# Two hybrid decoder layers mixing attention, mLSTM, gated delta rule, feed-forward

A Trainium2 kernel in Tile, and a series of changes to it. Each change is traced through the code, then its result is given.

Activations are kept transposed as `[P, KT, T]` tiles from the `big` tag, which has eleven slots, and scratch comes from the `sp` tags. `weights` loads each chunk on the sync queue and splits it into F32R high and low parts; `proj` and `proj_tok` add three products per 128-row slice and output half into a `pm` tile, and most other matmuls use the five `pq` slots. ScalarE runs the table functions with manual order edges in `act`, VectorE and GpSimd do the elementwise work, and TensorE does matmuls and transposes. Tile tracks the reads and writes of each tile, places the semaphores and passes a slot on when its readers are done. The phases run in code order: window attention with mLSTM, cross-attention, feed-forward, gated delta rule, and a last causal attention with log-sigmoid weights.

## The inputs

The reference program's inputs, by name, type and shape:

~~~text
x: float32 [1, 256, 1024]
mem: float32 [1, 256, 1024]
norm_mix_g: float32 [1, 1024]
w_in: float32 [1, 1024, 2824]
b_gate_if: float32 [1, 8]
conv_qk_w: float32 [1, 4, 1024]
conv_qk_b: float32 [1, 1024]
attn_sinks: float32 [1, 8]
w_out: float32 [1, 1024, 1024]
norm_xattn_g: float32 [1, 1024]
norm_mem_g: float32 [1, 1024]
wq_x: float32 [1, 1024, 1024]
wkv_x: float32 [1, 1024, 2048]
wo_x: float32 [1, 1024, 1024]
norm_ffn_g: float32 [1, 1024]
w_up: float32 [1, 1024, 5632]
conv_ffn_w: float32 [1, 3, 2816]
conv_ffn_b: float32 [1, 2816]
w_down: float32 [1, 2816, 1024]
norm_final_g: float32 [1024]
c_2: float32 [1, 1024]
norm_g_2: float32 [2, 1024]
w_ada_2: float32 [2, 1024, 3072]
b_ada_2: float32 [2, 3072]
w_in_a_2: float32 [1, 1024, 4112]
conv_w_a_2: float32 [1, 4, 3072]
a_log_a_2: float32 [1, 8]
dt_bias_a_2: float32 [1, 8]
o_gain_a_2: float32 [1, 128]
w_out_a_2: float32 [1, 1024, 1024]
kv_norm_g_2: float32 [1024]
w_ada_kv_2: float32 [1024, 2048]
b_ada_kv_2: float32 [2048]
w_kv_2: float32 [1024, 2048]
k_gain_2: float32 [64]
w_in_b_2: float32 [1, 1024, 2048]
q_gain_b_2: float32 [1, 64]
w_out_b_2: float32 [1, 1024, 1024]
~~~

## The kernel

This version passes the check below.

~~~python
import math
from contextlib import ExitStack
import numpy as np
import concourse.bass as bass
import concourse.tile as tile
from concourse import mybir
from concourse._compat import with_exitstack
F32 = mybir.dt.float32
F32R = mybir.dt.float32r
BF16 = mybir.dt.bfloat16
AF = mybir.ActivationFunctionType
ALU = mybir.AluOpType
AX = mybir.AxisListType
PSUM = bass.MemoryType.PSUM
P = 128
T = 256
D = 1024
KT = 8
DFF = 2816
EPS = 1e-6
NEG = -1e30
def _chunks(w, cols=256):
    k, n = w.shape
    return np.ascontiguousarray(
        w.reshape(k // P, P, n // cols, cols).transpose(2, 1, 0, 3))
def _cols(v):
    return v.reshape(-1, P).T
_VEC = {}
def _layout(inp):
    a = {}
    i = {k: np.asarray(v) for k, v in inp.items()}
    a["xT"] = np.ascontiguousarray(i["x"][0].T.reshape(KT, P, T).transpose(1, 0, 2))
    a["memT"] = np.ascontiguousarray(i["mem"][0].T.reshape(KT, P, T).transpose(1, 0, 2))
    perm = np.concatenate([np.arange(64) + 64 * h for j in range(4) for h in (j, j + 4)])
    w_in = i["w_in"][0]
    w_main = np.concatenate([w_in[:, :512][:, perm], w_in[:, 512:2816]], axis=1)
    a["w_in"] = _chunks(w_main)
    a["wg_m"] = np.ascontiguousarray(w_in[:, 2816:2824].reshape(KT, P, 8).transpose(1, 0, 2))
    w_out = i["w_out"][0]
    a["w_out"] = _chunks(np.concatenate([w_out[:512][perm], w_out[512:]], axis=0))
    a["wq"] = _chunks(i["wq_x"][0])
    a["wkv"] = _chunks(i["wkv_x"][0])
    a["wo"] = _chunks(i["wo_x"][0])
    up = i["w_up"][0]
    up = np.stack([up[:, :DFF].reshape(D, 22, P), up[:, DFF:].reshape(D, 22, P)], axis=2)
    a["w_up"] = _chunks(np.ascontiguousarray(up.reshape(D, 2 * DFF)))
    a["w_down"] = np.ascontiguousarray(
        i["w_down"][0].reshape(2, 11, P, 8, P).transpose(3, 0, 2, 1, 4).reshape(16, P, 11, P))
    def ada(w):
        n = w.shape[1] // D
        return w.reshape(KT, P, n, D).transpose(2, 0, 1, 3)
    a["w_ada"] = np.ascontiguousarray(np.concatenate(
        [ada(i["w_ada_2"][0]), ada(i["w_ada_kv_2"]), ada(i["w_ada_2"][1])], axis=0))
    w_a = i["w_in_a_2"][0]
    a["w_in_a"] = _chunks(np.ascontiguousarray(w_a[:, :4096]))
    a["wg_a"] = np.ascontiguousarray(w_a[:, 4096:].reshape(KT, P, 16).transpose(1, 0, 2))
    a["w_out_a"] = _chunks(i["w_out_a_2"][0])
    a["w_kv"] = _chunks(i["w_kv_2"])
    a["w_in_b"] = _chunks(i["w_in_b_2"][0])
    a["w_out_b"] = _chunks(i["w_out_b_2"][0])
    vec = []
    pos = 0
    def put(name, arr):
        nonlocal pos
        vec.append(np.asarray(arr, np.float32))
        _VEC[name] = (pos, pos + arr.shape[1])
        pos += arr.shape[1]
    put("g_mix", _cols(i["norm_mix_g"][0]))
    put("g_x", _cols(i["norm_xattn_g"][0]))
    put("g_mem", _cols(i["norm_mem_g"][0]))
    put("g_ffn", _cols(i["norm_ffn_g"][0]))
    put("g_fin", _cols(i["norm_final_g"]))
    put("g_a", _cols(i["norm_g_2"][0]))
    put("g_b", _cols(i["norm_g_2"][1]))
    put("g_kv", _cols(i["kv_norm_g_2"]))
    for t in range(4):
        put(f"cqk{t}", _cols(i["conv_qk_w"][0, t]))
    put("cqkb", _cols(i["conv_qk_b"][0]))
    for t in range(3):
        put(f"cff{t}", _cols(i["conv_ffn_w"][0, t]))
    put("cffb", _cols(i["conv_ffn_b"][0]))
    for t in range(4):
        put(f"ca{t}", _cols(i["conv_w_a_2"][0, t]))
    put("b_ada0", _cols(i["b_ada_2"][0]))
    put("b_adakv", _cols(i["b_ada_kv_2"]))
    put("b_ada1", _cols(i["b_ada_2"][1]))
    put("o_gain", i["o_gain_a_2"][0][:, None])
    put("k_gain", np.tile(i["k_gain_2"], 2)[:, None])
    put("q_gain", np.tile(i["q_gain_b_2"][0], 2)[:, None])
    put("c", _cols(i["c_2"][0]))
    put("sinks", np.tile(i["attn_sinks"][0][None], (P, 1)))
    put("a_log", np.tile(i["a_log_a_2"][0][None], (P, 1)))
    put("dt_b", np.tile(i["dt_bias_a_2"][0][None], (P, 1)))
    bg = np.zeros((P, 2), np.float32)
    bg[:4, 0] = i["b_gate_if"][0, :4]
    bg[:4, 1] = i["b_gate_if"][0, 4:]
    put("b_g", bg)
    a["vec"] = np.ascontiguousarray(np.concatenate(vec, axis=1))
    r = np.arange(P)[:, None]
    c = np.arange(P)[None, :]
    tab = []
    pos2 = 0
    def tput(name, arr):
        nonlocal pos2
        tab.append(np.asarray(arr, np.float32).reshape(P, -1))
        n = tab[-1].shape[1]
        _VEC[name] = (pos2, pos2 + n)
        pos2 += n
    tput("ident", np.eye(P))
    tput("ones", np.ones((P, P)))
    tput("bones", (r // 64 == c // 64))
    own = np.where(r >= c, r - c, 1e32)
    prev = np.where(c > r, r + P - c, 1e32)
    tput("dist", np.concatenate([own, prev, own], axis=1))
    tput("le", np.concatenate([(r <= c), np.ones((P, P))], axis=1))
    tput("gt", (r > c))
    tput("nge", -1.0 * (r >= c))
    tput("nones", -np.ones((P, P)))
    lv = []
    for l in range(7):
        b = 1 << l
        m = ((r // (2 * b)) == (c // (2 * b))) & ((r % (2 * b)) < b) & ((c % (2 * b)) >= b)
        lv.append(m if l == 0 else m.T)
    tput("lev0", lv[0])
    tput("levT", np.concatenate(lv[1:], axis=1))
    ohc = np.zeros((P, 4, 4))
    for h in range(4):
        ohc[:, h, h] = 1.0
    tput("ohc", ohc)
    tput("mgt", np.where(r > c, NEG, 0.0))
    tput("mge", np.where(r >= c, NEG, 0.0))
    a["tab"] = np.ascontiguousarray(np.concatenate(tab, axis=1))
    return a
@with_exitstack
def body(ctx: ExitStack, tc: tile.TileContext, a, out, dbg=None):
    nc = tc.nc
    cp = ctx.enter_context(tc.tile_pool(name="cp", bufs=1))
    wp = ctx.enter_context(tc.tile_pool(name="wp", bufs=3))
    bp = ctx.enter_context(tc.tile_pool(name="bp", bufs=11))
    sp = ctx.enter_context(tc.tile_pool(name="sp", bufs=3))
    pm = ctx.enter_context(tc.tile_pool(name="pm", bufs=3, space=PSUM))
    pq = ctx.enter_context(tc.tile_pool(name="pq", bufs=5, space=PSUM))
    uid = [0]
    def nm(s):
        uid[0] += 1
        return f"{s}{uid[0]}"
    def big(dt=F32, shape=(P, KT, T)):
        return bp.tile(list(shape), dt, tag="big", name=nm("big"))
    def psm():
        return pm.tile([P, 2, T], F32, tag="pm", name=nm("pm"))
    def psq(shape=(P, 512)):
        return pq.tile(list(shape), F32, tag="pq", name=nm("pq"))
    GEN = {256: ("s1", 8), 384: ("s15", 6), 512: ("s2", 5)}
    def sm(shape, tag=None, dt=F32, bufs=1):
        if tag is None:
            tag, bufs = GEN[int(np.prod(shape[1:]))]
        return sp.tile(list(shape), dt, tag=tag, name=nm(tag), bufs=bufs)
    V, S, G, PE = nc.vector, nc.scalar, nc.gpsimd, nc.tensor
    mm = PE.matmul
    SETS = {AF.Exp: "natural_log_exp_and_others", AF.Ln: "natural_log_exp_and_others",
            AF.Silu: "silu_and_others", AF.Sigmoid: "sigmoid_and_others"}
    phase = {"set": None, "load": None, "ops": []}
    NOSYNC = mybir.DependencyInfo(mybir.DependencyClass.NoSync, mybir.DependencyReason.DATA)
    def act(out, in_, func, **kw):
        want = SETS.get(func)
        if want is None:
            return S.activation(out, in_, func, **kw)
        if phase["set"] != want:
            ld = S.preload_act_table_set(want)
            for p in phase["ops"] or ([phase["load"]] if phase["load"] else []):
                tc.add_manual_dep(ld.ins, p.ins.name, NOSYNC, reason="table order")
            phase.update(set=want, load=ld, ops=[])
        i = S.activation(out, in_, func, **kw)
        tc.add_manual_dep(i.ins, phase["load"].ins.name, NOSYNC, reason="table order")
        phase["ops"].append(i)
        return i
    def dump(name, ap):
        if dbg is not None and name in dbg:
            nc.sync.dma_start(out=dbg[name], in_=ap)
    vec = cp.tile(list(a["vec"].shape), F32, name="vec")
    tab = cp.tile(list(a["tab"].shape), F32, name="tab")
    xT = big()
    memT = big()
    nc.sync.dma_start(out=memT, in_=a["memT"])
    nc.scalar.dma_start(out=vec, in_=a["vec"])
    nc.scalar.dma_start(out=tab, in_=a["tab"])
    nc.scalar.dma_start(out=xT, in_=a["xT"])
    def vc(name, j=0):
        s = _VEC[name][0]
        return vec[:, s + j:s + j + 1]
    def vr(name):
        s, e = _VEC[name]
        return vec[:, s:e]
    def tb(name, j=0, n=P):
        s = _VEC[name][0]
        return tab[:, s + j * n:s + (j + 1) * n]
    ident = tb("ident")
    ones = tb("ones")
    onec = ones[:, 0:1]
    mk16 = cp.tile([P, 3, P], BF16, name="mk16")
    V.tensor_copy(mk16[:, 0, :], ident)
    V.tensor_copy(mk16[:, 1, :], tb("mgt"))
    V.tensor_copy(mk16[:, 2, :], tb("mge"))
    tri = cp.tile([P, 2, P], F32R, name="tri")
    V.tensor_copy(tri[:, 0, :], tb("nge"))
    V.tensor_copy(tri[:, 1, :], tb("nones"))
    nge, nones = tri[:, 0, :], tri[:, 1, :]
    id16, mgt16, mge16 = mk16[:, 0, :], mk16[:, 1, :], mk16[:, 2, :]
    def weights(src, kt, n):
        raw = wp.tile([P, kt, n], F32, tag="raw", name=nm("raw"), bufs=3)
        nc.sync.dma_start(out=raw, in_=src)
        h = (kt + 1) // 2
        out = []
        for s in (slice(0, h), slice(h, kt)):
            m = s.stop - s.start
            hi = wp.tile([P, m, n], F32R, tag="whi", name=nm("whi"), bufs=4)
            lo = wp.tile([P, m, n], F32R, tag="wlo", name=nm("wlo"), bufs=4)
            S.activation(hi, raw[:, s, :], AF.Copy)
            V.tensor_tensor(lo, raw[:, s, :], hi.bitcast(F32), op=ALU.subtract)
            out += [(hi[:, k, :], lo[:, k, :]) for k in range(m)]
        return out
    def split(src, hi, lo):
        S.activation(hi, src, AF.Copy)
        V.tensor_tensor(lo, src, hi.bitcast(F32), op=ALU.subtract)
    def proj(src, hh, n=2):
        wt = weights(src, KT, n * P)
        ps = psm()
        for k in range(KT):
            whi, wlo = wt[k]
            for m in range(n):
                ms = slice(m * P, (m + 1) * P)
                mm(ps[:, m, :], lhsT=whi[:, ms], rhs=hh[0][:, k, :],
                   start=(k == 0 and m == 0), stop=False, skip_group_check=True)
                mm(ps[:, m, :], lhsT=whi[:, ms], rhs=hh[1][:, k, :],
                   start=False, stop=False, skip_group_check=True)
                mm(ps[:, m, :], lhsT=wlo[:, ms], rhs=hh[0][:, k, :],
                   start=False, stop=(k == KT - 1), skip_group_check=True)
        return ps
    def proj_tok(src, hh):
        wt = weights(src, KT, T)
        ps = psm()
        for k in range(KT):
            whi, wlo = wt[k]
            for t in range(2):
                q = slice(t * P, (t + 1) * P)
                mm(ps[:, t, :], lhsT=hh[0][:, k, q], rhs=whi,
                   start=(k == 0 and t == 0), stop=False, skip_group_check=True)
                mm(ps[:, t, :], lhsT=hh[0][:, k, q], rhs=wlo,
                   start=False, stop=False, skip_group_check=True)
                mm(ps[:, t, :], lhsT=hh[1][:, k, q], rhs=whi,
                   start=False, stop=(k == KT - 1), skip_group_check=True)
        return ps
    def rstd(ss, n, shape=(P, T), tag=None, bufs=1):
        w = int(np.prod(shape[1:]))
        own = None if w in GEN else "rstd%d" % w
        v, y, t = (sm(shape, own and own + x) for x in "vyt")
        r = sm(shape, tag, bufs=bufs) if tag else v
        V.tensor_scalar(v, ss, 1.0 / n, EPS, op0=ALU.mult, op1=ALU.add)
        act(y, v, AF.Ln)
        act(y, y, AF.Exp, scale=-0.5)
        V.tensor_tensor(t, y, y, op=ALU.mult)
        V.scalar_tensor_tensor(t, t, -0.5, v, op0=ALU.mult, op1=ALU.mult)
        V.scalar_tensor_tensor(r, t, 1.5, y, op0=ALU.add, op1=ALU.mult)
        return r
    def sumsq(x):
        ss = psq((P, T))
        acc = sm((P, T), "ssacc", bufs=2)
        G.tensor_tensor(acc, x[:, 0, :], x[:, 0, :], op=ALU.mult)
        for k in range(1, KT - 2):
            s = sm((P, T))
            G.tensor_tensor(s, x[:, k, :], x[:, k, :], op=ALU.mult)
            G.tensor_tensor(acc, acc, s, op=ALU.add)
        mm(ss, lhsT=ones, rhs=acc, start=True, stop=False)
        for k in (KT - 2, KT - 1):
            s = sm((P, T))
            S.activation(s, x[:, k, :], AF.Square)
            mm(ss, lhsT=ones, rhs=s, start=False, stop=(k == KT - 1))
        return ss
    def gained(x, g):
        hi, lo = big(F32R), big(F32R)
        for k in range(KT):
            t = sm((P, T))
            V.tensor_scalar(t, x[:, k, :], vc(g, k), None, op0=ALU.mult)
            split(t, hi[:, k, :], lo[:, k, :])
        return hi, lo
    def bc2(ap):
        return ap.unsqueeze(1).to_broadcast([P, 2, T])
    def ada_gemv(i, bias):
        acc = sm((P, D), "acc")
        for k in range(KT):
            raw = acc if k == 0 else wp.tile([P, D], F32, tag="araw", name=nm("araw"), bufs=2)
            nc.sync.dma_start(out=raw, in_=a["w_ada"][i, k])
            G.tensor_tensor(raw, raw, cact[:, k:k + 1].to_broadcast([P, D]), op=ALU.mult)
            if k:
                G.tensor_tensor(acc, acc, raw, op=ALU.add)
        o = cp.tile([P, 8], F32, name=nm("mod"))
        for q in range(2):
            pt = psq((P, 4, P))
            for j in range(4):
                PE.transpose(pt[:, j, :], acc[:, (4 * q + j) * P:(4 * q + j + 1) * P], ident)
            V.tensor_reduce(o[:, 4 * q:4 * q + 4], pt, axis=AX.X, op=ALU.add)
        V.tensor_tensor(o, o, bias, op=ALU.add)
        return o
    cact = cp.tile([P, 8], F32, name="cact")
    act(cact, vr("c"), AF.Silu)
    hm = gained(memT, "g_mem")
    ssm = psq((P, T))
    sa = sm((P, T), "ssacc", bufs=2)
    for k in range(KT):
        if k == 0:
            S.activation(sa, memT[:, 0, :], AF.Square)
        else:
            t = sm((P, T))
            S.activation(t, memT[:, k, :], AF.Square)
            V.tensor_tensor(sa, sa, t, op=ALU.add)
    mm(ssm, lhsT=ones, rhs=sa, start=True, stop=True)
    rm = rstd(ssm, D, tag="rs", bufs=2)
    pc = psq((P, 2))
    for t in range(2):
        mm(pc[:, t:t + 1], lhsT=sa[:, t * P:(t + 1) * P], rhs=onec, start=(t == 0), stop=True,
           skip_group_check=True)
    rmc = rstd(pc, D, (P, 2), tag="rmc")
    kxT = big()
    vx = big(F32, (P, 2, D))
    for c in range(4):
        ps = proj(a["wkv"][c], hm)
        V.tensor_tensor(kxT[:, 2 * c:2 * c + 2, :], ps, bc2(rm), op=ALU.mult)
    ssx = sumsq(xT)
    rx = rstd(ssx, D, tag="rs", bufs=2)
    hx = (big(F32R), big(F32R))
    for k in range(KT):
        t = sm((P, T))
        V.scalar_tensor_tensor(t, xT[:, k, :], vc("g_mix", k), rx, op0=ALU.mult, op1=ALU.mult)
        split(t, hx[0][:, k, :], hx[1][:, k, :])
    m1 = big()
    aqT, akT = m1[:, 0:4, :], m1[:, 4, :]
    av = m1[:, 5, :].rearrange("p (t n) -> p t n", t=2)
    mqk = big()
    m2 = big()
    mv = m2[:, 0:4, :].rearrange("p (t c) n -> p t (c n)", t=2)
    sg = m2[:, 4:8, :]
    for c in range(2):
        ps = proj(a["w_in"][c], hx)
        S.activation(aqT[:, 2 * c:2 * c + 2, :], ps, AF.Copy)
    wt = weights(a["w_in"][2], KT, T)
    ps = psm()
    pv = psq((P, 2, P))
    for k in range(KT):
        whi, wlo = wt[k]
        for i, (w, h) in enumerate(((whi, 0), (whi, 1), (wlo, 0))):
            mm(ps[:, 0, :], lhsT=w[:, 0:P], rhs=hx[h][:, k, :],
               start=(k == 0 and i == 0), stop=(k == KT - 1 and i == 2))
        for t in range(2):
            for i, (w, h) in enumerate(((whi, 0), (wlo, 0), (whi, 1))):
                mm(pv[:, t, :], lhsT=hx[h][:, k, t * P:(t + 1) * P], rhs=w[:, P:2 * P],
                   start=(k == 0 and i == 0 and t == 0), stop=(k == KT - 1 and i == 2),
                   skip_group_check=True)
    S.activation(akT, ps[:, 0, :], AF.Copy)
    S.activation(av, pv, AF.Copy)
    gw = cp.tile([P, KT, 8], F32, name="gw")
    nc.scalar.dma_start(out=gw, in_=a["wg_m"])
    gwh = cp.tile([P, KT, 8], F32R, name="gwh")
    gwl = cp.tile([P, KT, 8], F32R, name="gwl")
    split(gw, gwh, gwl)
    def conv(ps, taps, names, j, bias=None, out=None):
        y = sm((P, T)) if out is None else out
        if bias is None:
            S.activation(y, ps, AF.Identity, scale=vc(names + str(taps - 1), j))
        else:
            S.activation(y, ps, AF.Identity, scale=vc(names + str(taps - 1), j), bias=vc(bias, j))
        for s in range(1, taps):
            V.scalar_tensor_tensor(y[:, s:], ps[:, :T - s], vc(names + str(taps - 1 - s), j),
                                   y[:, s:], op0=ALU.mult, op1=ALU.add)
        return y
    for c in range(4):
        ps = proj(a["w_in"][3 + c], hx)
        for m in range(2):
            y = conv(ps[:, m, :], 4, "cqk", 2 * c + m, "cqkb")
            act(mqk[:, 2 * c + m, :], y, AF.Silu)
    for c in range(2):
        ps = proj_tok(a["w_in"][7 + c], hx)
        S.activation(mv[:, :, c * T:(c + 1) * T], ps, AF.Copy)
    for c in range(2):
        ps = proj(a["w_in"][9 + c], hx)
        act(sg[:, 2 * c:2 * c + 2, :], ps, AF.Sigmoid)
    pif = psq((4, 2, T))
    for g in range(2):
        for k in range(KT):
            for i, (w, h) in enumerate(((gwh, 0), (gwh, 1), (gwl, 0))):
                mm(pif[:, g, :], lhsT=w[:, k, g * 4:g * 4 + 4], rhs=hx[h][:, k, :],
                   start=(k == 0 and i == 0), stop=(k == KT - 1 and i == 2))
    rows_ = big()
    gi, gf, ge, gB, gG, gm = (rows_[0:4, i, :] for i in range(6))
    gA, gn, rd = gi, gf, ge
    one4 = ones[0:4, 0:1].to_broadcast([4, T])
    V.tensor_scalar(gi, pif[:, 0, :], vc("b_g", 0)[0:4], None, op0=ALU.add)
    V.tensor_scalar(gf, pif[:, 1, :], vc("b_g", 1)[0:4], None, op0=ALU.add)
    S.activation(ge, gf, AF.Abs)
    act(ge, ge, AF.Exp, scale=-1.0)
    act(ge, ge, AF.Ln, bias=1.0)
    V.scalar_tensor_tensor(ge, gf, 0.0, ge, op0=ALU.min, op1=ALU.subtract)
    V.tensor_tensor_scan(gB, one4, ge, 0.0, op0=ALU.mult, op1=ALU.add)
    V.tensor_tensor(gA, gi, gB, op=ALU.subtract)
    V.tensor_tensor_scan(gG, gA, gA, 0.0, op0=ALU.max, op1=ALU.max)
    V.tensor_tensor(gm, gB, gG, op=ALU.add)
    act(gm, gm, AF.Exp, scale=-1.0)
    V.tensor_scalar(gn, gG, -1.0, None, op0=ALU.mult)
    pac = psq((P, 2, 4))
    for t in range(2):
        PE.transpose(pac[:, t, :], gA[:, t * P:(t + 1) * P], ident[0:4, 0:4])
    acol = sm((P, 2, 4), "acol")
    V.tensor_copy(acol, pac)
    cat = (big(F32R), big(F32R))
    mx = sm((P, 8, 2), "mx")
    nmx = sm((P, 8, 2), "nmx")
    es = sm((P, 8, 2), "es")
    den = sm((P, 8, 2), "den")
    tscs = [big(F32, (P, 4, 384)) for _ in range(2)]
    tsc = [tscs[h // 4][:, h % 4, :] for h in range(8)]
    for h in range(8):
        j, b = h % 4, (h // 4) * 64
        bs = slice(b, b + 64)
        pss = psq((P, 384))
        mm(pss[:, 0:P], lhsT=aqT[bs, j, 0:P], rhs=akT[bs, 0:P], start=True, stop=True)
        mm(pss[:, P:384], lhsT=aqT[bs, j, P:T], rhs=akT[bs, :], start=True, stop=True)
        V.scalar_tensor_tensor(tsc[h], tb("dist", 0, 384), -8.0 * 2.0 ** -(h + 1), pss,
                               op0=ALU.mult, op1=ALU.add)
        V.tensor_reduce(mx[:, h, 0:1], tsc[h][:, 0:P], axis=AX.X, op=ALU.max)
        V.tensor_reduce(mx[:, h, 1:2], tsc[h][:, P:384], axis=AX.X, op=ALU.max)
    sk = vr("sinks").unsqueeze(2).to_broadcast([P, 8, 2])
    V.scalar_tensor_tensor(nmx, mx, 0.125, sk, op0=ALU.mult, op1=ALU.max)
    V.tensor_tensor(es, sk, nmx, op=ALU.subtract)
    V.tensor_scalar(nmx, nmx, -1.0, None, op0=ALU.mult)
    act(es, es, AF.Exp)
    for h in range(8):
        for n, q in ((0, slice(0, P)), (1, slice(P, 384))):
            act(tsc[h][:, q], tsc[h][:, q], AF.Exp, scale=0.125,
                         bias=nmx[:, h, n:n + 1], accum_out=den[:, h, n:n + 1])
    V.tensor_tensor(den, den, es, op=ALU.add)
    V.reciprocal(den, den)
    pos = {}
    for h in [0, 4, 1, 5, 2, 6, 3, 7]:
        j, b = h % 4, (h // 4) * 64
        bs = slice(b, b + 64)
        for n, q in ((0, slice(0, P)), (1, slice(P, 384))):
            V.tensor_scalar(tsc[h][:, q], tsc[h][:, q], den[:, h, n:n + 1], None, op0=ALU.mult)
        pt = psq((P, 384))
        for q in range(3):
            PE.transpose(pt[:, q * P:(q + 1) * P], tsc[h][:, q * P:(q + 1) * P], ident)
        pT = sm((P, 384))
        S.activation(pT, pt, AF.Copy)
        if b == 0:
            pos[j] = psq((P, T))
        po = pos[j]
        mm(po[bs, :], lhsT=av[:, 0, bs], rhs=pT[:, 0:T], start=True, stop=False)
        mm(po[bs, P:T], lhsT=av[:, 1, bs], rhs=pT[:, T:384], start=False, stop=True)
        if b:
            split(po, cat[0][:, j, :], cat[1][:, j, :])
    def onehot(h):
        o = sm((16, P), "oh", bufs=3)
        G.tensor_copy(o, ident[0:16, h:h + 1].to_broadcast([16, P]))
        return o
    pd = psq((4, T))
    for h in range(4):
        pe = psq((P, 384))
        oh = onehot(h)[0:4]
        mm(pe[:, 0:T], lhsT=oh, rhs=gn, start=True, stop=False, skip_group_check=True)
        mm(pe[:, T:384], lhsT=oh, rhs=gn[:, P:T], start=False, stop=False, skip_group_check=True)
        mm(pe[:, 0:P], lhsT=id16, rhs=mgt16, start=False, stop=False, skip_group_check=True)
        mm(pe[:, T:384], lhsT=id16, rhs=mgt16, start=False, stop=True, skip_group_check=True)
        W = sm((P, 384))
        act(W[:, 0:T], pe[:, 0:T], AF.Exp, bias=acol[:, 0, h:h + 1])
        act(W[:, T:384], pe[:, T:384], AF.Exp, bias=acol[:, 1, h:h + 1])
        pss = psq((P, 384))
        mm(pss[:, 0:T], lhsT=mqk[:, 4 + h, 0:P], rhs=mqk[:, h, :], start=True, stop=True)
        mm(pss[:, T:384], lhsT=mqk[:, 4 + h, P:T], rhs=mqk[:, h, P:T], start=True, stop=True)
        s2 = sm((P, 384))
        V.scalar_tensor_tensor(s2, pss, 128.0 ** -0.5, W, op0=ALU.mult, op1=ALU.mult)
        pn = psq((P, T))
        hs = slice(h * P, (h + 1) * P)
        mm(pn, lhsT=mv[:, 0, hs], rhs=s2[:, 0:T], start=True, stop=False)
        mm(pn[:, P:T], lhsT=mv[:, 1, hs], rhs=s2[:, T:384], start=False, stop=True)
        oc = tb("ohc", h, 4)
        mm(pd, lhsT=oc, rhs=s2[:, 0:T], start=(h == 0), stop=False)
        mm(pd[:, P:T], lhsT=oc, rhs=s2[:, T:384], start=False, stop=(h == 3))
        V.tensor_tensor(sg[:, h, :], pn, sg[:, h, :], op=ALU.mult)
    S.activation(rd, pd, AF.Abs)
    V.tensor_tensor(rd, rd, gm, op=ALU.max)
    V.reciprocal(rd, rd)
    for h in range(4):
        pb = psq((P, T))
        mm(pb, lhsT=onehot(h)[0:4], rhs=rd, start=True, stop=True)
        t2 = sm((P, T))
        V.tensor_tensor(t2, sg[:, h, :], pb, op=ALU.mult)
        split(t2, cat[0][:, 4 + h, :], cat[1][:, 4 + h, :])
    for c in range(4):
        ps = proj_tok(a["wkv"][4 + c], hm)
        for t in range(2):
            V.tensor_scalar(vx[:, t, c * T:(c + 1) * T], ps[:, t, :], rmc[:, t:t + 1], None, op0=ALU.mult)
    def residual(src, hh, x):
        xn = big()
        for c in range(4):
            ps = proj(src[c], hh)
            V.tensor_tensor(xn[:, 2 * c:2 * c + 2, :], ps, x[:, 2 * c:2 * c + 2, :], op=ALU.add)
        return xn
    x1 = residual(a["w_out"], cat, xT)
    dump("x_mix", x1)
    sh0 = ada_gemv(0, vr("b_ada0")[:, 0:8])
    sc0 = ada_gemv(1, vr("b_ada0")[:, 8:16])
    gt0 = ada_gemv(2, vr("b_ada0")[:, 16:24])
    mg0 = cp.tile([P, 8], F32, name="mg0")
    V.scalar_tensor_tensor(mg0, sc0, 1.0, vr("g_a"), op0=ALU.add, op1=ALU.mult)
    hq = gained(x1, "g_x")
    rq = rstd(sumsq(x1), D, tag="rs", bufs=2)
    qxT = big()
    for c in range(4):
        ps = proj(a["wq"][c], hq)
        V.tensor_tensor(qxT[:, 2 * c:2 * c + 2, :], ps, bc2(rq), op=ALU.mult)
    cat2 = (big(F32R), big(F32R))
    for h in range(4):
        PT = sm((P, 2, T))
        for n in range(2):
            q = slice(n * P, (n + 1) * P)
            pss = psq((P, T))
            for d in range(2):
                mm(pss, lhsT=qxT[:, 2 * h + d, q], rhs=kxT[:, 2 * h + d, :], start=(d == 0), stop=(d == 1))
            m1 = sm((P, 3), "xm", bufs=3)
            V.tensor_reduce(m1[:, 0:1], pss, axis=AX.X, op=ALU.max)
            V.tensor_scalar(m1[:, 0:1], m1[:, 0:1], -0.0625, None, op0=ALU.mult)
            p = sm((P, T))
            act(p, pss, AF.Exp, scale=0.0625, bias=m1[:, 0:1], accum_out=m1[:, 1:2])
            V.reciprocal(m1[:, 2:3], m1[:, 1:2])
            V.tensor_scalar(p, p, m1[:, 2:3], None, op0=ALU.mult)
            pt = psq((P, 2, P))
            for m in range(2):
                PE.transpose(pt[:, m, :], p[:, m * P:(m + 1) * P], ident)
            S.activation(PT[:, :, q], pt, AF.Copy)
        for d in range(2):
            po = psq((P, T))
            cs = slice(h * 256 + d * P, h * 256 + (d + 1) * P)
            for m in range(2):
                mm(po, lhsT=vx[:, m, cs], rhs=PT[:, m, :], start=(m == 0), stop=(m == 1))
            split(po, cat2[0][:, 2 * h + d, :], cat2[1][:, 2 * h + d, :])
    x2 = residual(a["wo"], cat2, x1)
    dump("x_xattn", x2)
    shk = ada_gemv(3, vr("b_adakv")[:, 0:8])
    sck = ada_gemv(4, vr("b_adakv")[:, 8:16])
    sh1 = ada_gemv(5, vr("b_ada1")[:, 0:8])
    sc1 = ada_gemv(6, vr("b_ada1")[:, 8:16])
    gt1 = ada_gemv(7, vr("b_ada1")[:, 16:24])
    mgk = cp.tile([P, 8], F32, name="mgk")
    V.scalar_tensor_tensor(mgk, sck, 1.0, vr("g_kv"), op0=ALU.add, op1=ALU.mult)
    mg1 = cp.tile([P, 8], F32, name="mg1")
    V.scalar_tensor_tensor(mg1, sc1, 1.0, vr("g_b"), op0=ALU.add, op1=ALU.mult)
    hf = gained(x2, "g_ffn")
    rf = rstd(sumsq(x2), D, tag="rs", bufs=2)
    uh = [big(F32R) for _ in range(3)]
    ul = [big(F32R) for _ in range(3)]
    for m in range(22):
        ps = proj(a["w_up"][m], hf)
        p = sm((P, 2, T))
        V.tensor_tensor(p, ps, bc2(rf), op=ALU.mult)
        y = conv(p[:, 0, :], 3, "cff", m, "cffb")
        act(y, y, AF.Silu)
        t = sm((P, T))
        G.tensor_tensor(t, y, p[:, 1, :], op=ALU.mult)
        split(t, uh[m // 8][:, m % 8, :], ul[m // 8][:, m % 8, :])
    x3 = big()
    for m in range(8):
        ps = psm()
        n = 0
        for hf_ in range(2):
            wt = weights(a["w_down"][2 * m + hf_], 11, P)
            for k in range(11):
                whi, wlo = wt[k]
                kk = hf_ * 11 + k
                for w, u in ((whi, uh), (whi, ul), (wlo, uh)):
                    mm(ps[:, 0, :], lhsT=w, rhs=u[kk // 8][:, kk % 8, :], start=(n == 0), stop=(n == 65))
                    n += 1
        V.tensor_tensor(x3[:, m, :], ps[:, 0, :], x2[:, m, :], op=ALU.add)
    dump("x_ffn", x3)
    r3 = rstd(sumsq(x3), D, tag="rs", bufs=2)
    y0 = big()
    for k in range(KT):
        V.scalar_tensor_tensor(y0[:, k, :], x3[:, k, :], vc("g_fin", k), r3, op0=ALU.mult, op1=ALU.mult)
    dump("x1", y0)
    def modulated(x, r, mg, sh):
        hi, lo = big(F32R), big(F32R)
        for k in range(KT):
            t = sm((P, T))
            V.scalar_tensor_tensor(t, x[:, k, :], mg[:, k:k + 1], r, op0=ALU.mult, op1=ALU.mult)
            V.tensor_scalar(t, t, sh[:, k:k + 1], None, op0=ALU.add)
            split(t, hi[:, k, :], lo[:, k, :])
        return hi, lo
    ry = rstd(sumsq(y0), D, tag="rs", bufs=2)
    ha = modulated(y0, ry, mg0, sh0)
    gwa = cp.tile([P, KT, 16], F32, name="gwa")
    nc.scalar.dma_start(out=gwa, in_=a["wg_a"])
    gwah = cp.tile([P, KT, 16], F32R, name="gwah")
    gwal = cp.tile([P, KT, 16], F32R, name="gwal")
    split(gwa, gwah, gwal)
    pg = psq((P, 2, 16))
    for t in range(2):
        for k in range(KT):
            for i, (w, h) in enumerate(((gwah, 0), (gwal, 0), (gwah, 1))):
                mm(pg[:, t, :], lhsT=ha[h][:, k, t * P:(t + 1) * P], rhs=w[:, k, :],
                   start=(k == 0 and i == 0), stop=(k == KT - 1 and i == 2))
    def gc(tag, n=8):
        return sm((P, 2, n), tag)
    beta, ga, gx_, gdec = gc("beta"), gc("ga"), gc("gx_"), gc("gdec")
    act(beta, pg[:, :, 0:8], AF.Exp, scale=-1.0)
    V.tensor_scalar(beta, beta, 1.0, None, op0=ALU.add)
    V.reciprocal(beta, beta)
    dtb = vr("dt_b").unsqueeze(1).to_broadcast([P, 2, 8])
    V.tensor_tensor(ga, pg[:, :, 8:16], dtb, op=ALU.add)
    S.activation(gx_, ga, AF.Abs)
    act(gx_, gx_, AF.Exp, scale=-1.0)
    act(gx_, gx_, AF.Ln, bias=1.0)
    V.scalar_tensor_tensor(ga, ga, 0.0, gx_, op0=ALU.max, op1=ALU.add)
    ea = sm((P, 8), "ea")
    act(ea, vr("a_log"), AF.Exp)
    V.scalar_tensor_tensor(gdec, ga, -1.0, ea.unsqueeze(1).to_broadcast([P, 2, 8]),
                           op0=ALU.mult, op1=ALU.mult)
    qkv = [big(), big(), big()]
    pn = psq((P, 2, 16))
    def qkv_chunk(c):
        ps = proj(a["w_in_a"][c], ha)
        for m in range(2):
            j = 2 * c + m
            d = qkv[j // 8][:, j % 8, :]
            conv(ps[:, m, :], 4, "ca", j, out=d)
            if j < 16:
                act(d, d, AF.Silu)
                sq = sm((P, T))
                G.tensor_tensor(sq, d, d, op=ALU.mult)
                for t in range(2):
                    mm(pn[:, t, j:j + 1], lhsT=sq[:, t * P:(t + 1) * P], rhs=onec,
                       start=(t == 0 and first[0]), stop=True, skip_group_check=True)
                    first[0] = False
    first = [True]
    for c in (4, 5, 6, 7, 0, 1, 2, 3):
        qkv_chunk(c)
    rn = rstd(pn, 1.0, (P, 2, 16), tag="rn")
    rows = gc("rows", 16)
    V.tensor_scalar(rows[:, :, 0:8], rn[:, :, 0:8], 128.0 ** -0.5, None, op0=ALU.mult)
    V.tensor_tensor(rows[:, :, 8:16], rn[:, :, 8:16], beta, op=ALU.mult)
    prow = psq((16, 2, P))
    for t in range(2):
        PE.transpose(prow[:, t, :], rows[:, t, :], ident)
    rowT = sm((16, T), "rowT")
    V.tensor_copy(rowT, prow)
    AT_ = [big(F32, (P, 4, 384)) for _ in range(2)]
    U_ = [big(F32, (P, 4, 384)) for _ in range(2)]
    AT = [AT_[h // 4][:, h % 4, :] for h in range(8)]
    U = [U_[h // 4][:, h % 4, :] for h in range(8)]
    le = tb("le", 0, 256)
    gt = tb("gt")
    for h in range(8):
        qT, kT = (qkv[i][:, h, :] for i in range(2))
        g0 = sm((P, 384))
        G.tensor_tensor(g0[:, 0:T], le, gdec[:, 0, h:h + 1].to_broadcast([P, T]), op=ALU.mult)
        G.tensor_tensor(g0[:, T:384], le[:, 0:P], gdec[:, 1, h:h + 1].to_broadcast([P, P]), op=ALU.mult)
        pe = psq((P, 384))
        mm(pe[:, 0:T], lhsT=gt, rhs=g0[:, 0:T], start=True, stop=False, skip_group_check=True)
        mm(pe[:, P:T], lhsT=ones, rhs=g0[:, T:384], start=False, stop=False, skip_group_check=True)
        mm(pe[:, T:384], lhsT=gt, rhs=g0[:, T:384], start=False, stop=False, skip_group_check=True)
        mm(pe[:, 0:P], lhsT=id16, rhs=mgt16, start=False, stop=False, skip_group_check=True)
        mm(pe[:, T:384], lhsT=id16, rhs=mgt16, start=False, stop=True, skip_group_check=True)
        dec = sm((P, 384))
        act(dec, pe, AF.Exp)
        for dst, src, r0 in ((U, kT, 8), (AT, qT, 0)):
            pb = psq((P, T))
            mm(pb, lhsT=onehot(r0 + h), rhs=rowT, start=True, stop=True)
            n = sm((P, T))
            V.tensor_tensor(n, src, pb, op=ALU.mult)
            ps = psq((P, 384))
            mm(ps[:, 0:T], lhsT=kT[:, 0:P], rhs=n, start=True, stop=True)
            mm(ps[:, T:384], lhsT=kT[:, P:T], rhs=n[:, P:T], start=True, stop=True)
            V.scalar_tensor_tensor(dst[h][:, 0:T], ps[:, 0:T], rn[:, 0, 8 + h:9 + h], dec[:, 0:T],
                                   op0=ALU.mult, op1=ALU.mult)
            V.scalar_tensor_tensor(dst[h][:, T:384], ps[:, T:384], rn[:, 1, 8 + h:9 + h], dec[:, T:384],
                                   op0=ALU.mult, op1=ALU.mult)
    for c in range(8, 12):
        qkv_chunk(c)
    act(qkv[2], qkv[2], AF.Silu)
    bV = big(F32, (P, 2, 8, P))
    for h in range(8):
        pt = psq((P, 2, P))
        for t in range(2):
            PE.transpose(pt[:, t, :], qkv[2][:, h, t * P:(t + 1) * P], ident)
        for t in range(2):
            V.tensor_scalar(bV[:, t, h, :], pt[:, t, :], beta[:, t, h:h + 1], None, op0=ALU.mult)
    NG, GB = 4, 4
    X_, Y_ = big(F32, (P, NG, GB, P)), big(F32, (P, NG, GB, P))
    Xs = [X_[:, g] for g in range(NG)]
    Ys = [Y_[:, g] for g in range(NG)]
    blk = [(h, t) for h in range(8) for t in range(2)]
    def ublk(i):
        h, t = blk[i]
        return U[h][:, 0:P] if t == 0 else U[h][:, T:384]
    for g in range(NG):
        for q in range(GB):
            t = sm((P, P), "y1", bufs=1)
            G.tensor_tensor(t, ublk(g * GB + q), tb("lev0"), op=ALU.mult)
            G.tensor_tensor(Ys[g][:, q, :], ident, t, op=ALU.subtract)
        px = psq((P, GB, P))
        for q in range(GB):
            PE.transpose(px[:, q, :], Ys[g][:, q, :], ident)
        S.activation(Xs[g], px, AF.Copy)
    zs = big()
    zc = [0]
    def z_chunk():
        c = zc[0]
        if c < 4:
            ps = proj(a["w_in_a"][12 + c], ha)
            S.activation(zs[:, 2 * c:2 * c + 2, :], ps, AF.Copy)
            zc[0] += 1
    for l in range(1, 7):
        b = 1 << l
        mk = tb("levT", l - 1).unsqueeze(1).to_broadcast([P, GB, P])
        t2s, pys, pxs = {}, {}, {}
        for g in range(NG):
            pt = psq((P, GB, P))
            for q in range(GB):
                mm(pt[:, q, :], lhsT=ublk(g * GB + q), rhs=Xs[g][:, q, :], start=True, stop=True)
            t2s[g] = sm((P, GB, P))
            V.tensor_tensor(t2s[g], pt, mk, op=ALU.mult)
        for g in range(NG):
            if l < 6:
                px = psq((P, GB, P))
                for q in range(GB):
                    mm(px[:, q, :], lhsT=Ys[g][:, q, :], rhs=t2s[g][:, q, :], start=True, stop=True)
                xv, pv = (v.rearrange("p g (n two b) -> p (g n) two b", two=2, b=b)[:, :, 0, :]
                          for v in (Xs[g], px))
            py = psq((P, GB, P))
            for q in range(GB):
                mm(py[:, q, :], lhsT=t2s[g][:, q, :], rhs=Ys[g][:, q, :], start=True, stop=True)
            if l < 6:
                V.tensor_tensor(xv, xv, pv, op=ALU.subtract)
            yv, pv = (v.rearrange("p g (n two b) -> p (g n) two b", two=2, b=b)[:, :, 1, :]
                      for v in (Ys[g], py))
            V.tensor_tensor(yv, yv, pv, op=ALU.subtract)
    for _ in range(4):
        z_chunk()
    act(zs, zs, AF.Silu)
    cat3 = (big(F32R), big(F32R))
    for h in range(8):
        Y0 = Ys[(2 * h) // GB][:, (2 * h) % GB, :]
        Y1 = Ys[(2 * h + 1) // GB][:, (2 * h + 1) % GB, :]
        pv = psq((P, 3, P))
        vn = sm((P, 3, P))
        mm(pv[:, 0, :], lhsT=Y0, rhs=bV[:, 0, h, :], start=True, stop=True)
        S.activation(vn[:, 0, :], pv[:, 0, :], AF.Copy)
        mm(pv[:, 1, :], lhsT=U[h][:, P:T], rhs=vn[:, 0, :], start=True, stop=True)
        V.tensor_tensor(vn[:, 1, :], bV[:, 1, h, :], pv[:, 1, :], op=ALU.subtract)
        mm(pv[:, 2, :], lhsT=Y1, rhs=vn[:, 1, :], start=True, stop=True)
        S.activation(vn[:, 2, :], pv[:, 2, :], AF.Copy)
        po = psq((P, T))
        mm(po, lhsT=vn[:, 0, :], rhs=AT[h][:, 0:T], start=True, stop=False)
        mm(po[:, P:T], lhsT=vn[:, 2, :], rhs=AT[h][:, T:384], start=False, stop=True)
        sq = sm((P, T))
        S.activation(sq, po, AF.Square)
        pr = psq((P, T))
        mm(pr, lhsT=ones, rhs=sq, start=True, stop=True)
        r = rstd(pr, 128.0)
        t1 = sm((P, T))
        V.scalar_tensor_tensor(t1, po, vc("o_gain"), r, op0=ALU.mult, op1=ALU.mult)
        V.tensor_tensor(t1, t1, zs[:, h, :], op=ALU.mult)
        split(t1, cat3[0][:, h, :], cat3[1][:, h, :])
    y1 = big()
    for c in range(4):
        ps = proj(a["w_out_a"][c], cat3)
        for m in range(2):
            k = 2 * c + m
            V.scalar_tensor_tensor(y1[:, k, :], ps[:, m, :], gt0[:, k:k + 1], y0[:, k, :],
                                   op0=ALU.mult, op1=ALU.add)
    dump("x_gdn", y1)
    r1 = rstd(sumsq(y1), D, tag="rs", bufs=2)
    hk = modulated(y1, r1, mgk, shk)
    hb = modulated(y1, r1, mg1, sh1)
    zb = big()
    for c in range(4):
        ps = proj(a["w_in_b"][4 + c], hb)
        act(zb[:, 2 * c:2 * c + 2, :], ps, AF.Silu)
    bones = tb("bones")
    def headnorm(src, hh, gain, scale):
        o = big()
        for c in range(4):
            ps = proj(src[c], hh)
            sq = sm((P, 2, T))
            S.activation(sq, ps, AF.Square)
            pr = psq((P, 2, T))
            mm(pr, lhsT=bones, rhs=sq, start=True, stop=True)
            r = rstd(pr, 64.0, (P, 2, T))
            V.scalar_tensor_tensor(o[:, 2 * c:2 * c + 2, :], ps, vc(gain), r, op0=ALU.mult, op1=ALU.mult)
            if scale is not None:
                V.tensor_scalar(o[:, 2 * c:2 * c + 2, :], o[:, 2 * c:2 * c + 2, :], scale, None, op0=ALU.mult)
        return o
    kb_ = headnorm([a["w_kv"][c] for c in range(4)], hk, "k_gain", None)
    qb_ = headnorm([a["w_in_b"][c] for c in range(4)], hb, "q_gain", 0.125)
    vb = big(F32, (P, 2, D))
    for c in range(4):
        ps = proj_tok(a["w_kv"][4 + c], hk)
        S.activation(vb[:, :, c * T:(c + 1) * T], ps, AF.Copy)
    cat4 = (big(F32R), big(F32R))
    for j, par in [(j, par) for j in range(0, 8, 2) for par in range(2)]:
        bs = slice(par * 64, par * 64 + 64)
        pa = psq((P, 2, T))
        pb = psq((P, 2, P))
        for i in range(2):
            mm(pa[:, i, :], lhsT=kb_[bs, j + i, 0:P], rhs=qb_[bs, j + i, :],
               start=(i == 0), stop=False, skip_group_check=True)
            mm(pb[:, i, :], lhsT=kb_[bs, j + i, P:T], rhs=qb_[bs, j + i, P:T],
               start=(i == 0), stop=False, skip_group_check=True)
        mk = mge16.unsqueeze(1).to_broadcast([P, 2, P])
        mm(pa[:, :, 0:P], lhsT=id16, rhs=mk, start=False, stop=False, skip_group_check=True)
        mm(pb, lhsT=id16, rhs=mk, start=False, stop=False, skip_group_check=True)
        em = big(F32, (P, 2, 768))
        e, m = em[:, 0, :], em[:, 1, :]
        V.tensor_scalar(m[:, 0:512], pa, 0.0, None, op0=ALU.max)
        V.tensor_scalar(m[:, 512:768], pb, 0.0, None, op0=ALU.max)
        V.scalar_tensor_tensor(e[:, 0:512], m[:, 0:512], -2.0, pa, op0=ALU.mult, op1=ALU.add)
        V.scalar_tensor_tensor(e[:, 512:768], m[:, 512:768], -2.0, pb, op0=ALU.mult, op1=ALU.add)
        act(e, e, AF.Exp)
        act(e, e, AF.Ln, bias=1.0)
        G.tensor_tensor(m, m, e, op=ALU.add)
        sp2 = big(F32R, (P, 2, 768))
        shi, slo = sp2[:, 0, :], sp2[:, 1, :]
        S.activation(shi, m, AF.Copy)
        V.tensor_tensor(slo, m, shi.bitcast(F32), op=ALU.subtract)
        for last, x in ((False, shi), (True, slo)):
            xa = x[:, 0:512].rearrange("p (i t) -> p i t", i=2)
            xb = x[:, 512:768].rearrange("p (i t) -> p i t", i=2)
            mm(pa, lhsT=nge, rhs=xa, start=False, stop=False, skip_group_check=True)
            mm(pa[:, :, P:T], lhsT=nones, rhs=xb, start=False, stop=last, skip_group_check=True)
            mm(pb, lhsT=nge, rhs=xb, start=False, stop=last, skip_group_check=True)
        w = e
        act(w[:, 0:512], pa, AF.Exp)
        act(w[:, 512:768], pb, AF.Exp)
        if par == 0:
            po = psm()
        for i in range(2):
            h = 2 * (j + i) + par
            vs = slice(h * 64, (h + 1) * 64)
            mm(po[bs, i, :], lhsT=vb[:, 0, vs], rhs=w[:, i * T:(i + 1) * T],
               start=(i == 0), stop=False, skip_group_check=True)
            mm(po[bs, i, P:T], lhsT=vb[:, 1, vs], rhs=w[:, 512 + i * P:512 + (i + 1) * P],
               start=False, stop=True, skip_group_check=True)
        if par:
            t1 = sm((P, 2, T))
            V.tensor_tensor(t1, po, zb[:, j:j + 2, :], op=ALU.mult)
            split(t1, cat4[0][:, j:j + 2, :], cat4[1][:, j:j + 2, :])
    for c in range(4):
        ps = proj(a["w_out_b"][c], cat4)
        o = sm((P, 2, T))
        for m in range(2):
            k = 2 * c + m
            V.scalar_tensor_tensor(o[:, m, :], ps[:, m, :], gt1[:, k:k + 1], y1[:, k, :],
                                   op0=ALU.mult, op1=ALU.add)
        nc.sync.dma_start(out=out[:, 2 * c:2 * c + 2, :], in_=o)
def kernel(**inputs):
    import concourse.bacc as _bacc
    from concourse.bass_utils import run_bass_kernel_spmd as _run
    nc = _bacc.Bacc("TRN2", target_bir_lowering=False, num_devices=1)
    arrays = {f"in_{k}": v for k, v in _layout(inputs).items()}
    a = {k[3:]: nc.dram_tensor(k, v.shape, mybir.dt.from_np(v.dtype), kind="ExternalInput").ap()
         for k, v in arrays.items()}
    out = nc.dram_tensor("out_dram", (P, KT, T), F32, kind="ExternalOutput").ap()
    with tile.TileContext(nc) as tc:
        body(tc, a, out)
    r = _run(nc, [arrays], core_ids=[0])
    o = np.asarray(r.results[0]["out_dram"])
    return np.ascontiguousarray(o.transpose(1, 0, 2).reshape(D, T).T)[None]
~~~

## The check

Each version is built for the chip and then run in the instruction-level simulator with its race detector on. The run must end, and the outputs must be finite and agree with the reference within bounds. A version can fail by a data race (a PSUM bank conflict among them), a semaphore race, a deadlock, NaN or inf, wrong values, a read of memory that it has not written, or a refusal by the build. The simulator fills memory that was never written with NaN and refuses most reads of bytes that still belong to an earlier tile. Tile gives a tile its slot at its first write; tiles of one tag take their slots in the order in which the code first writes them, while other ready work may be reordered; a deadlock over slots is found when the kernel is built.

## Change 1, to the kernel above

~~~diff
--- before.py
+++ after.py
@@ -815,8 +815,8 @@
         mk = mge16.unsqueeze(1).to_broadcast([P, 2, P])
         mm(pa[:, :, 0:P], lhsT=id16, rhs=mk, start=False, stop=False, skip_group_check=True)
         mm(pb, lhsT=id16, rhs=mk, start=False, stop=False, skip_group_check=True)
-        em = big(F32, (P, 2, 768))
-        e, m = em[:, 0, :], em[:, 1, :]
+        e = sm((P, 768), "se", bufs=2)
+        m = sm((P, 768), "sm", bufs=2)
         V.tensor_scalar(m[:, 0:512], pa, 0.0, None, op0=ALU.max)
         V.tensor_scalar(m[:, 512:768], pb, 0.0, None, op0=ALU.max)
         V.scalar_tensor_tensor(e[:, 0:512], m[:, 0:512], -2.0, pa, op0=ALU.mult, op1=ALU.add)
~~~

The attention loop over `j` and `par` now takes `e` and `m` from two new two-slot `sp` tags, `se` and `sm`, instead of halves of one `big` tile. Two things are to be checked: whether the four added 768-column slots fit in SBUF beside the other pools, and whether each `e` slot stays owned until the `vb` matmuls have read it as `w`.

`sm((P, 768), "se", bufs=2)` asks for 768 fp32 columns, 3,072 bytes per partition, so the tags `se` and `sm` add four slots, 12,288 bytes. The other `sp` tags hold 8 × 1,024 for `s1`, 6 × 1,536 for `s15`, 5 × 2,048 for `s2`, 4,096 for `acc`, 2,048 each for `ssacc` and `rs`, 1,536 for `oh`, 1,024 for `rowT` and 1,952 for `y1` and the small tags. `sp` therefore needs 52,640 bytes.

`wp` takes 65,536. `bp` keeps eleven slots of 8,192, 90,112, although `em` is gone. `tab` alone has 2,576 columns, 10,304 bytes. The sum is 218,592. The Trainium skill page "SBUF — State Buffer" leaves about 208 KiB, 212,992 bytes, after the descriptor scratch, so `sp` does not fit.

`w = e` only renames the tile, so the `vb` matmuls count as accessors of `e` and its slot is held until they have read it. That ownership holds, but the pool cannot be placed at all.

Verdict: the build refuses it.

Result: the version was refused by the build.

~~~text
ValueError: Not enough space for pool "sp" with 51.40625 kb per partition, max_allocated=0 in MemoryType.SB. There was 39.875 kb per partition left
  Pool allocated at kernel.py:140
  line 870, in kernel: body(tc, a, out)
~~~

## Change 2, to the kernel above

~~~diff
--- before.py
+++ after.py
@@ -223,6 +223,7 @@
         S.activation(hi, src, AF.Copy)
         V.tensor_tensor(lo, src, hi.bitcast(F32), op=ALU.subtract)
     def proj(src, hh, n=2):
+        ada_step()
         wt = weights(src, KT, n * P)
         ps = psm()
         for k in range(KT):
@@ -237,6 +238,7 @@
                    start=False, stop=(k == KT - 1), skip_group_check=True)
         return ps
     def proj_tok(src, hh):
+        ada_step()
         wt = weights(src, KT, T)
         ps = psm()
         for k in range(KT):
@@ -285,7 +287,8 @@
         return hi, lo
     def bc2(ap):
         return ap.unsqueeze(1).to_broadcast([P, 2, T])
-    def ada_gemv(i, bias):
+    mods = {}
+    def ada_gemv(i, name, bias):
         acc = sm((P, D), "acc")
         for k in range(KT):
             raw = acc if k == 0 else wp.tile([P, D], F32, tag="araw", name=nm("araw"), bufs=2)
@@ -293,6 +296,8 @@
             G.tensor_tensor(raw, raw, cact[:, k:k + 1].to_broadcast([P, D]), op=ALU.mult)
             if k:
                 G.tensor_tensor(acc, acc, raw, op=ALU.add)
+            yield
+        yield
         o = cp.tile([P, 8], F32, name=nm("mod"))
         for q in range(2):
             pt = psq((P, 4, P))
@@ -300,6 +305,20 @@
                 PE.transpose(pt[:, j, :], acc[:, (4 * q + j) * P:(4 * q + j + 1) * P], ident)
             V.tensor_reduce(o[:, 4 * q:4 * q + 4], pt, axis=AX.X, op=ALU.add)
         V.tensor_tensor(o, o, bias, op=ALU.add)
+        mods[name] = o
+        yield
+    def ada_all():
+        for i, (name, v, j) in enumerate((
+                ("sh0", "b_ada0", 0), ("sc0", "b_ada0", 8), ("gt0", "b_ada0", 16),
+                ("shk", "b_adakv", 0), ("sck", "b_adakv", 8),
+                ("sh1", "b_ada1", 0), ("sc1", "b_ada1", 8), ("gt1", "b_ada1", 16))):
+            yield from ada_gemv(i, name, vr(v)[:, j:j + 8])
+    ada_it = ada_all()
+    def ada_step():
+        next(ada_it, None)
+    def mod_gain(sc, g):
+        o = cp.tile([P, 8], F32, name=nm("mg"))
+        V.scalar_tensor_tensor(o, mods[sc], 1.0, vr(g), op0=ALU.add, op1=ALU.mult)
         return o
     cact = cp.tile([P, 8], F32, name="cact")
     act(cact, vr("c"), AF.Silu)
@@ -505,11 +524,6 @@
         return xn
     x1 = residual(a["w_out"], cat, xT)
     dump("x_mix", x1)
-    sh0 = ada_gemv(0, vr("b_ada0")[:, 0:8])
-    sc0 = ada_gemv(1, vr("b_ada0")[:, 8:16])
-    gt0 = ada_gemv(2, vr("b_ada0")[:, 16:24])
-    mg0 = cp.tile([P, 8], F32, name="mg0")
-    V.scalar_tensor_tensor(mg0, sc0, 1.0, vr("g_a"), op0=ALU.add, op1=ALU.mult)
     hq = gained(x1, "g_x")
     rq = rstd(sumsq(x1), D, tag="rs", bufs=2)
     qxT = big()
@@ -543,15 +557,6 @@
             split(po, cat2[0][:, 2 * h + d, :], cat2[1][:, 2 * h + d, :])
     x2 = residual(a["wo"], cat2, x1)
     dump("x_xattn", x2)
-    shk = ada_gemv(3, vr("b_adakv")[:, 0:8])
-    sck = ada_gemv(4, vr("b_adakv")[:, 8:16])
-    sh1 = ada_gemv(5, vr("b_ada1")[:, 0:8])
-    sc1 = ada_gemv(6, vr("b_ada1")[:, 8:16])
-    gt1 = ada_gemv(7, vr("b_ada1")[:, 16:24])
-    mgk = cp.tile([P, 8], F32, name="mgk")
-    V.scalar_tensor_tensor(mgk, sck, 1.0, vr("g_kv"), op0=ALU.add, op1=ALU.mult)
-    mg1 = cp.tile([P, 8], F32, name="mg1")
-    V.scalar_tensor_tensor(mg1, sc1, 1.0, vr("g_b"), op0=ALU.add, op1=ALU.mult)
     hf = gained(x2, "g_ffn")
     rf = rstd(sumsq(x2), D, tag="rs", bufs=2)
     uh = [big(F32R) for _ in range(3)]
@@ -593,7 +598,7 @@
             split(t, hi[:, k, :], lo[:, k, :])
         return hi, lo
     ry = rstd(sumsq(y0), D, tag="rs", bufs=2)
-    ha = modulated(y0, ry, mg0, sh0)
+    ha = modulated(y0, ry, mod_gain("sc0", "g_a"), mods["sh0"])
     gwa = cp.tile([P, KT, 16], F32, name="gwa")
     nc.scalar.dma_start(out=gwa, in_=a["wg_a"])
     gwah = cp.tile([P, KT, 16], F32R, name="gwah")
@@ -772,12 +777,12 @@
         ps = proj(a["w_out_a"][c], cat3)
         for m in range(2):
             k = 2 * c + m
-            V.scalar_tensor_tensor(y1[:, k, :], ps[:, m, :], gt0[:, k:k + 1], y0[:, k, :],
+            V.scalar_tensor_tensor(y1[:, k, :], ps[:, m, :], mods["gt0"][:, k:k + 1], y0[:, k, :],
                                    op0=ALU.mult, op1=ALU.add)
     dump("x_gdn", y1)
     r1 = rstd(sumsq(y1), D, tag="rs", bufs=2)
-    hk = modulated(y1, r1, mgk, shk)
-    hb = modulated(y1, r1, mg1, sh1)
+    hk = modulated(y1, r1, mod_gain("sck", "g_kv"), mods["shk"])
+    hb = modulated(y1, r1, mod_gain("sc1", "g_b"), mods["sh1"])
     zb = big()
     for c in range(4):
         ps = proj(a["w_in_b"][4 + c], hb)
@@ -855,7 +860,7 @@
         o = sm((P, 2, T))
         for m in range(2):
             k = 2 * c + m
-            V.scalar_tensor_tensor(o[:, m, :], ps[:, m, :], gt1[:, k:k + 1], y1[:, k, :],
+            V.scalar_tensor_tensor(o[:, m, :], ps[:, m, :], mods["gt1"][:, k:k + 1], y1[:, k, :],
                                    op0=ALU.mult, op1=ALU.add)
         nc.sync.dma_start(out=out[:, 2 * c:2 * c + 2, :], in_=o)
 def kernel(**inputs):
~~~

The `ada_gemv` work becomes a generator advanced one step by each `proj` or `proj_tok` call, with results kept in `mods`. Two things are to be checked: whether enough `ada_step` calls precede each `mods` lookup to have stored that entry, and whether the `acc`, `araw` and `pq` slots used by the interleaved steps are always freed without waiting on later work.

One vector takes ten `ada_step` calls: eight for the passes of `for k in range(KT)`, one for the second `yield`, and a tenth that transposes, reduces and stores `mods[name]`. Calls 10, 20 and 30 store `sh0`, `sc0` and `gt0`; 40 and 50 store `shk` and `sck`; 60 and 70 store `sh1` and `sc1`; 80 stores `gt1`. Before `ha` there are 4 + 2 + 4 + 2 + 2 + 4 + 4 + 4 + 4 + 22 = 52 calls. `gt0` is first read after call 69, `hk` and `hb` are built after 72, and `gt1` is read after 89. Every lookup finds its entry.

`acc` has one slot; its last readers are the eight transposes of the tenth call, which stand before the next vector's first DMA. Each `araw` tile is loaded, multiplied and added within one call. Each `pt` is reduced in the call that fills it, and the only `pq` tile open across calls is `pn`, which leaves four. Each slot wait points to earlier code, so no circle forms.

Verdict: it passes the check.

Result: the version passed the check.

## Change 3, to the kernel above

~~~diff
--- before.py
+++ after.py
@@ -808,10 +808,9 @@
         pa = psq((P, 2, T))
         pb = psq((P, 2, P))
         for i in range(2):
-            mm(pa[:, i, :], lhsT=kb_[bs, j + i, 0:P], rhs=qb_[bs, j + i, :],
-               start=(i == 0), stop=False, skip_group_check=True)
-            mm(pb[:, i, :], lhsT=kb_[bs, j + i, P:T], rhs=qb_[bs, j + i, P:T],
-               start=(i == 0), stop=False, skip_group_check=True)
+            bs = slice(i * 64, i * 64 + 64)
+            mm(pa[:, i, :], lhsT=kb_[bs, j, 0:P], rhs=qb_[bs, j, :], start=(i == 0), stop=False, skip_group_check=True)
+            mm(pb[:, i, :], lhsT=kb_[bs, j, P:T], rhs=qb_[bs, j, P:T], start=(i == 0), stop=False, skip_group_check=True)
         mk = mge16.unsqueeze(1).to_broadcast([P, 2, P])
         mm(pa[:, :, 0:P], lhsT=id16, rhs=mk, start=False, stop=False, skip_group_check=True)
         mm(pb, lhsT=id16, rhs=mk, start=False, stop=False, skip_group_check=True)
~~~

The score matmuls into `pa` and `pb` now set `bs` from `i` and read chunk `j` of `kb_` and `qb_`, instead of the `par` half of chunk `j + i`. Two things are to be checked: whether score `i` belongs to the head `h` whose `vb` columns it weights, and whether `bs` after that loop selects the half of `po` that `par` requires.

Chunk `j` of `kb_` holds heads `2j` and `2j + 1`, so score `i` now belongs to head `2j + i`, while the values use `h = 2 * (j + i) + par`; for `par` 0 and `i` 1 that is `2j + 1` against `2j + 2`. After the loop `bs` is always 64 to 128, so both `par` rounds write the upper half of `po` and the lower half is read unwritten. Both faults lie at or after the `vb` matmuls.

An earlier line decides. `pa` is `(P, 2, T)` in fp32, 2,048 bytes, exactly one bank. For `i` 0 its operands start at partition 0, and for `i` 1 at partition 64, each 64 rows deep: two row tiles of one tiling mode. Each writes 256 columns of `pa` on all 128 partitions, and only a `pb` matmul stands between, with no wait. The Trainium skill page "PSUM — Partial Sum Buffer" says that different row tiles must not write one bank at the same time and that software must order them. The first round, `j` 0 and `par` 0, already holds this unordered pair.

Verdict: it fails with a data race.

Result: the version failed with a data race.

~~~text
PsumBankConflict: PSUM bank conflict (core 0): PE WRITE(pq1463_9299) and the earlier PE WRITE(pq1463_9299) both use PSUM bank 5, partitions 0-31, and nothing orders them: the earlier instruction is PE instruction #5662 and engine PE is only synchronized with PE instructions through #5565. PSUM collision: two Tensor Engine matmuls from different row tiles (stationary operands at SBUF partitions 0 and 64, tiling mode 64x128) write the same PSUM bank quadrant (partitions 0-127 and 0-127) without ordering. The PE array runs different row tiles of one tiling mode concurrently; on trn2 this is NRT error 1004 (PSUM_COLLISION) at 4 or more fp32 columns per matmul and silently wrong sums at 1-2 columns. Order the two with a semaphore wait, or put them on different banks. (neuron-cc's scheduler fences such pairs, in a pass concourse does not run; Tile serializes the accesses to each PSUM bank.)
[cut]
~~~

## Change 4, on top of change 2

~~~diff
--- before.py
+++ after.py
@@ -296,8 +296,6 @@
             G.tensor_tensor(raw, raw, cact[:, k:k + 1].to_broadcast([P, D]), op=ALU.mult)
             if k:
                 G.tensor_tensor(acc, acc, raw, op=ALU.add)
-            yield
-        yield
         o = cp.tile([P, 8], F32, name=nm("mod"))
         for q in range(2):
             pt = psq((P, 4, P))
~~~

Two yields are removed from `ada_gemv`, so each `ada_step` call runs one whole modulation vector until the generator is exhausted. Two things are to be checked: whether the single `acc` slot is released by the transposes of one vector before the next vector's first write needs it, and whether all eight `mods` entries are still stored before their lookups.

The `yield` left in `ada_gemv` follows `mods[name] = o`, so one call runs the eight passes over `k`, both `pt` rounds and the store. `acc` is written by the DMA of `k == 0`, multiplied in place, updated by seven adds and read by 2 × 4 transposes, all in that call. The next vector's DMA into `acc` comes one call later, so its wait is on transposes already placed. The seven `araw` tiles pass through two slots, each freed by its own multiply and add. Each `pt` is emptied by `V.tensor_reduce` at once. `ssm`, `pc`, `ssx` and `pv` are read out by `rstd` or `S.activation(av, pv, AF.Copy)` before the calls that follow them, so `pq` has room.

Calls 1 to 8 store `sh0` to `gt1` in turn: four in the `kxT` loop, two in the `aqT` loop, two in the first half of the `mqk` loop. The first lookup, `mod_gain("sc0", "g_a")`, comes after 52 calls. From the ninth call on, `next(ada_it, None)` returns `None` and emits nothing.

Verdict: it passes the check.

Result: the version passed the check.
